# A change to a kernel

A Trainium2 kernel in raw Bass. Each change is traced through the code before it is run; then its result is given, and at the end why.

## The inputs

From the reference program:

~~~python
D_MODEL = 1024
BATCH = 1
SEQ = 256
DEPTH = 2
N_BRANCH = 4
HEAD_DIM = 64
BRANCH_WIDTH = D_MODEL // N_BRANCH
N_HEADS = BRANCH_WIDTH // HEAD_DIM
NORM_EPS = 1e-6
RW_DECAY_LORA = 64
RW_AAA_LORA = 64
RW_GATE_LORA = 128
RW_DECAY_SCALE = 0.606531
RW_LN_EPS = 64e-5
SB_BLOCK = 128
RET_CHUNK = 128
RET_GN_EPS = 1e-5
ROPE_BASE = 10000.0
CONV_WIDTH = 31
CONV_LN_EPS = 1e-5
D_FF = 2816
N_EXPERTS = 8
TOP_K = 2
D_FF_EXPERT = 1408
MOE_BLOCK = 256
RW_IN = 3 * BRANCH_WIDTH + RW_DECAY_LORA + RW_AAA_LORA + RW_GATE_LORA
SB_IN = 3 * BRANCH_WIDTH
RET_IN = 4 * BRANCH_WIDTH
CONV_IN = 2 * BRANCH_WIDTH
N_IN = RW_IN + SB_IN + RET_IN + CONV_IN
MIX_SPLITS = [RW_IN, RW_IN + SB_IN, RW_IN + SB_IN + RET_IN]
RW_SPLITS = [BRANCH_WIDTH, 2 * BRANCH_WIDTH, 3 * BRANCH_WIDTH,
             3 * BRANCH_WIDTH + RW_DECAY_LORA, 3 * BRANCH_WIDTH + RW_DECAY_LORA + RW_AAA_LORA]
RMS_EPS = 1e-6
ROPE_THETA = 500000.0
SSD_HEAD_DIM = 64
SSD_D_INNER = D_MODEL
SSD_GROUPS = 4
def setup_inputs(seed=0):
    out = dict(first_inputs(seed))
    for name, value in second_inputs(seed + 1).items():
        if name != "x":
            out[name + "_2"] = value
    return out
def setup_inputs(seed=0):
    import zlib
    import numpy as np
    out = dict(_drawn_inputs(seed))
    spreads = {}
    factors = {'rw_k_k': 3.319,
     'rw_ln_b': 8.0,
     'sb_q_norm': 2.706,
     'conv_b': 6.321,
     'conv_ln_b': 8.0,
     'even_conv_b_2': 6.727,
     'even_q_norm_2': 8.0,
     'even_k_norm_2': 8.0,
     'odd_norm_w_2': 6.285,
     'odd_q_norm_2': 8.0,
     'odd_k_norm_2': 8.0}
    for name, (base, spread) in spreads.items():
        noise = np.random.default_rng([zlib.crc32(name.encode()), seed]).standard_normal(out[name].shape)
        drawn = base * np.exp(spread * noise) if base else spread * noise
        out[name] = jnp.asarray(drawn.astype(out[name].dtype))
    for name, factor in factors.items():
        out[name] = (out[name] * factor).astype(out[name].dtype)
    return out
~~~

## The kernel

This version passes the check below. Parts that the changes do not touch are left out, as marked.

~~~python
import concourse.bass as bass
from concourse import mybir
from contextlib import ExitStack
from collections import namedtuple
import numpy as np
F = mybir.dt.float32
U32 = mybir.dt.uint32
I32 = mybir.dt.int32
R = mybir.dt.float32r
ALU = mybir.AluOpType
ACT = mybir.ActivationFunctionType
AX = mybir.AxisListType
# ... lines 13 to 128 left out
Load = namedtuple("Load", "src kt n turn place")
def piece_by_piece(w):
    fixed, experts = [], []
    for piece in loads(w)[0]:
        if piece.turn is None:
            fixed.append(piece.src[None])
        elif piece.turn == 0:
            experts.append(piece.src)
    def laid(pieces, n):
        out = np.zeros((n, len(pieces), 128, SLOT), np.float32)
        for j, z in enumerate(pieces):
# ... lines 140 to 146 left out
NARROW = 2
# ... lines 148 to 150 left out
def loads(w):
    out, at = [], {}
    def piece(name, j, src):
        at[name, j] = len(out)
        out.append(Load(src, src.shape[0] // 128, src.shape[1], None, sum(z.turn is None for z in out)))
    def expert_piece(name, j, W, r0, r1, c0, c1, turn):
        at[name, j] = len(out)
        out.append(Load(W[:, r0:r1, c0:c1], (r1 - r0) // 128, c1 - c0, turn, sum(z.turn == turn for z in out)))
    def cols(name, W, c0, c1):
        for j, c in enumerate(range(c0, c1, 256)):
            piece(name, j, W[:, c:min(c + 256, c1)])
    def mix(l):
        W = w["w_in"][l]
        cols(f"rw{l}", W, 0, 1024)
        cols(f"cf{l}", W, 2816, 3328)
        cols(f"sb{l}", W, 1024, 1792)
        cols(f"g3{l}", w["w_gate"][l, 3], 0, 1024)
# ... lines 168 to 248 left out
def build(nc, w, shapes, cst, par, xT, outT):
    ctx = ExitStack()
    with ctx:
        def sb(name, n, p=128, dt=F):
# ... lines 253 to 257 left out
        CT = {"c0": sb("c0", offsets(CONSTS["c0"])[1])}
        CT["c1"] = CT["c2"] = sb("c1", offsets(CONSTS["c1"])[1])
        P_ = sb("par", pn)
        X_ = sb("X", 2048)
        ring_at = nc.sbuf_base
        ring_ = sb("ring", RAW * SLOT)
        ring_lo = nc.alloc_sbuf_tensor_at("s_ring_lo", [128, RAW * SLOT], R, offset=ring_at)
        Hh_, Hl_, wh_ = (sb(k, n, dt=R) for k, n in (("Hh", 2048), ("Hl", 2048), ("wh", PARTS * SLOT)))
        R_ = sb("roots", 336)
        base = nc.sbuf_base
        A_ = sb("arena", ARENA)
        Z_ = nc.alloc_sbuf_tensor_at("s_arena_r", [128, ARENA], R, offset=base)
        B = [ctx.enter_context(nc.psum_tensor(f"b{i}", [128, 512], F)) for i in range(8)]
        LOADS, li = loads({k: np.broadcast_to(np.float32(0), n) for k, n in shapes.items()})
# ... lines 272 to 277 left out
        sems = {"PE": sem("tensor_done"), "V": sem("vector_done"), "A": sem("scalar_done"), "G": sem("gpsimd_done")}
# ... lines 279 to 330 left out
            at = ar.at
            return ar(*shape), Arena(at)(*shape, dt=R)
        def cut(P2, f):
            return tuple(f(z) for z in P2)
        def stt(e, out, a, s, b, o0, o1):
            return e.scalar_tensor_tensor(out=out, in0=a, scalar=s, in1=b, op0=o0, op1=o1)
        def ts(e, out, a, s1, s2, o0, o1=None):
            return e.tensor_scalar(out, a, s1, None, o0) if o1 is None else e.tensor_scalar(out, a, s1, s2, o0, o1)
        def tanh2(e, out, x, bias=0.0):
            return e.activation(out, x, ACT.Tanh, bias=bias, scale=0.5)
        def copy(e, out, x, scale=1.0):
            return e.activation(out, x, ACT.Copy, scale=scale)
        def exp(e, out, x, **k):
            return e.activation(out, x, ACT.Exp, **k)
        def root(e, x, y, a):
            ts(e, y.bitcast(I32), x.bitcast(I32), -0.5, 1595932665.0, MUL, ADD).then_inc(*up("V"))
            e.wait_ge(*now("V"))
            stt(e, a, y, -0.703952253, y, MUL, MUL).then_inc(*up("V"))
            e.wait_ge(*now("V"))
            e.tensor_tensor(a, a, x, MUL).then_inc(*up("V"))
            e.wait_ge(*now("V"))
            stt(e, y, a, 0.703952253 * 2.38924456, y, ADD, MUL).then_inc(*up("V"))
            e.wait_ge(*now("V"))
            stt(e, a, y, 0.375 ** 0.5, y, MUL, MUL).then_inc(*up("V"))
            e.wait_ge(*now("V"))
            e.tensor_tensor(a, a, x, MUL).then_inc(*up("V"))
            e.wait_ge(*now("V"))
            stt(e, a, a, -1.25 / 0.375 ** 0.5, a, ADD, MUL).then_inc(*up("V"))
            e.wait_ge(*now("V"))
            return stt(e, y, a, 1.875, y, ADD, MUL)
        def sums(e, cols_, tiles):
            for i in range(2):
                for j, s_ in enumerate(tiles):
                    last = mm(e, cols_[:, i, j, :], s_[:, 128 * i:128 * i + 128], c("blk")[:, 0:65:64], True)
            return last
        def spread(e, b, rs, js):
            for q, j in enumerate(js):
                for i in range(2):
                    for h in range(2):
                        last = mm(e, b[64 * h:64 * h + 64, T * q + 128 * i:T * q + 128 * i + 128],
                                  rs[:, i, j, h:h + 1].broadcast_to([128, 64]), ident, True)
            return last
        def factor_view(rs, n):
            return rs[1][:, 0:4 * n].rearrange("p (i j h) -> p i j h", i=2, h=2)
        def raw_of(i):
            s = i % RAW
            return ring_[:, s * SLOT:s * SLOT + LOADS[i].kt * LOADS[i].n]
        def parts_of(i):
            q, s = i % PARTS, i % RAW
            n = LOADS[i].kt * LOADS[i].n
            return wh_[:, q * SLOT:q * SLOT + n], ring_lo[:, s * SLOT:s * SLOT + n]
        def wts(i):
            return cut(parts_of(i), lambda z: z.rearrange("p (k n) -> p k n", k=LOADS[i].kt))
        def unsplit(e, i):
            e.wait_ge(landed[i % RAW], 16 * (i // RAW + 1))
            return raw_of(i).rearrange("p (k n) -> p k n", k=LOADS[i].kt)
        FIRST = li["xu", (0, 0, 1, 0)]
        HALVED = (0, 1, FIRST, li["exbc", 1])
        def in_halves(i, q, views):
            if i not in HALVED:
                return "%s", views
            n = LOADS[i].kt * LOADS[i].n // 2
            return "%s" if q else "%s half", [z[:, n * q:n * q + n] for z in views]
        def round_piece(e, i):
            if i == FIRST:
                e.wait_ge(expert_half, 16)
            else:
                e.wait_ge(landed[i % RAW], 16 * (i // RAW + 1))
            if i >= PARTS:
                e.wait_ge(*on("used", i - PARTS))
            for q in range(2 if i in HALVED else 1):
                if i == FIRST and q:
                    e.wait_ge(landed[i % RAW], 16 * (i // RAW + 1))
                round_part(e, i, q)
        def round_part(e, i, q):
            z, to = in_halves(i, q, (parts_of(i)[0], raw_of(i)))
            copy(e, to[0], to[1]).then_inc(*up("A", z % "hi", i))
        def pool_free(e):
            if now("G")[1]:
                e.wait_ge(*now("G"))
# ... lines 411 to 417 stand in the diff
            for q in range(2 if i in HALVED else 1):
                rest_part(e, i, q, engine)
        def rest_part(e, i, q, engine):
            hi, lo = parts_of(i)
            z, (l_, r_, h_) = in_halves(i, q, (lo, raw_of(i), hi))
            e.wait_ge(*on(z % "hi", i))
            e.tensor_tensor(l_, r_, h_.bitcast(F), SUB).then_inc(*up(engine, z % "lo", i))
        late_pieces = {li["xu", (0, 0, 1, h)] for h in range(2)}
        def rounds(e, i):
            for j in range(0 if i == 0 else i + AHEAD, min(i + AHEAD + 1, len(LOADS))):
                if j not in late_pieces and j not in unsplit_pieces:
                    round_piece(e, j)
        def rests(e, i):
            for j in range(0 if i == 0 else i + AHEAD, min(i + AHEAD + 1, len(LOADS))):
                if j not in pool_pieces and j not in late_pieces and j not in unsplit_pieces:
                    rest_piece(e, j, "V")
        def column_tile(e, i, b, rhs, q):
            wv, kt, n = wts(i), LOADS[i].kt, LOADS[i].n
            for k in range(kt):
                last = mm3(e, b[0:min(128, n - 128 * q), T * q:T * q + T], cut(wv, lambda z: z[:, k, 128 * q:128 * q + 128]),
                           cut(rhs, lambda z: z[:, k, :]), k == 0)
            return last
        def feature(e, i, b, rhs):
            e.wait_ge(*on("lo", i))
            for q in range(LOADS[i].n // 128):
                last = column_tile(e, i, b, rhs, q)
            last.then_inc(*up("PE", "used", i))
        def token(e, i, blk, b):
            wv, n = wts(i), LOADS[i].n
            if blk == 0:
                e.wait_ge(*on("lo", i))
            for k in range(8):
                last = mm3(e, b[:, 0:n], cut(H, lambda z: z[:, k, 128 * blk:128 * blk + 128]), cut(wv, lambda z: z[:, k, :]), k == 0)
            last.then_inc(*(up("PE", "used", i) if blk else up("PE", "half", i)))
        NORM_BANK = [B[4], B[4], B[4], B[4], B[3], B[0]]
        NORM_KEY = ["nm0", "nf0", "nm1", "nf1", "en", "on"]
        def x_done(n, j):
            return ("spread", 7, j) if n == 4 else ("added", n, j)
        def square(e, n, j):
            SQj = SQ[:, 2 * j:2 * j + 2, :]
            e.activation(SQj, X[:, 2 * j:2 * j + 2, :], ACT.Square).then_inc(*up("A", "square", n, j))
        def join_squares(e, n, j):
            e.wait_ge(*on("square", n, 0))
            e.wait_ge(*on("square", n, j))
            if j > 1:
                e.wait_ge(*on("joined", n, j - 1))
            e.tensor_tensor(SQ[:, 0:2, :], SQ[:, 0:2, :], SQ[:, 2 * j:2 * j + 2, :], ADD).then_inc(*up("V", "joined", n, j))
        def sum_squares(e, n, j):
            b = NORM_BANK[n]
            e.wait_ge(*on("square", n, j))
            if j == 0:
                e.wait_ge(*on("joined", n, 1 if n == 4 else 2))
            for i in range(2):
                for k in (2 * j, 2 * j + 1):
                    last = mm(e, b[:, 128 * i:128 * i + 128], SQ[:, k, 128 * i:128 * i + 128], c("ones"), k == 0 and i == 0)
            last.then_inc(*up("PE", "squares", n, j))
        def fill(e, b, n):
            for _ in range(n):
                mm(e, b[:, 0:128], c("ones"), ident, True)
        SUMMED = {4: (0, 2, 3)}
        def zeros_pe(e, b, n):
            e.wait_ge(warm, 1)
            for _ in range(n):
                mm(e, b[:, 0:128], WIDE[:, 0:128], WIDE[:, 0:128], True)
        def norm_pe(e, n):
            b, r = NORM_BANK[n], rt2[1][:, 0:2]
            e.wait_ge(*on("norm root", n))
            for i in range(2):
                last = mm(e, b[:, 128 * i:128 * i + 128], r[:, i:i + 1].broadcast_to([128, 128]), ident, True)
            last.then_inc(*up("PE", "norm wide", n))
        def begin_pe(e, n, pieces, between=None):
            for z, (i, b) in enumerate(pieces):
                wv = wts(i)
                e.wait_ge(*on("lo half" if i in HALVED else "lo", i))
                for k in range(8):
                    if i in HALVED and k == 4:
                        e.wait_ge(*on("lo", i))
                    if between and z == 0 and k == 2:
                        between()
                    if (z, k) == {0: (1, 2), 4: (1, 2), 2: (1, 0)}.get(n, (0, 7)):
# ... lines 498 to 552 left out
        def by_pairs(e, i, b, rhs, ready):
            wv = wts(i)
            e.wait_ge(*on("lo", i))
            for k in range(8):
                if k % 2 == 0:
                    e.wait_ge(*ready[k // 2])
                for q in range(LOADS[i].n // 128):
                    last = mm3(e, b[:, T * q:T * q + T], cut(wv, lambda z: z[:, k, 128 * q:128 * q + 128]), cut(rhs, lambda z: z[:, k, :]), k == q == 0)
            last.then_inc(*up("PE", "used", i))
        ar = Arena(0)
        pz = ar(8, T + 1)
        M = ar(8, T)
        merged = [ar(2, T) for _ in range(2)]
        own = ar.at
        MP = two_parts(Arena(own), 8, T)
        sq_qk, sq_v = ar(4, T), ar(2, T)
        sub1 = Arena(ar.at, ar.at + 1792)
        two_at = sub1.hi
        rqk, rv, rg = (Arena(two_at + o)(n, T) for o, n in ((0, 4), (4 * T, 2), (6 * T, 2)))
        cab = rqk
        sub2 = Arena(two_at + 4 * T, two_at + 8 * T)
        sub3 = Arena(two_at + 8 * T, two_at + 12 * T)
        rw = Arena(sub3.hi)
        rp = Arena(rw.lo)(8, T)
        Gm, Ym, AR = rw(2, 4, 256), rw(2, 4, 64), rw(2, 4, 2, 64)
        bz_at = rw.at
        rd = Arena(bz_at)(8, T)
        rw = Arena(bz_at + 8 * T)
        nb = rw(4)
        sig, aa, cum, kk, rtmp, bon, gg = (rw(2, T) for _ in range(7))
        Pp, Pi, Pm = rw(2, T), rw(2, T), rw(2, T)
        om, St = rw(2), rw(2, 128)
        la = Arena(rw.lo + 8 * T + 512)
        lw, lam, lg = la(256), la(256), la(256)
        pzf = pz.rearrange("p a b -> p (a b)")
        tok = [pzf[:, 512 * j:512 * j + 512].rearrange("p (a b) -> p a b", a=2) for j in range(3)]
        BV = [cum, sq_qk[:, 0:2, :], rqk[:, 0:2, :], cab[:, 0:2, :]]
        BP = [two_parts(Arena(at), 2, T) for at in (bz_at, sub1.lo, sub3.lo, sub2.lo)]
        s_tmp = Arena(sub1.lo)(4, T)
        s_w = [Arena(sub1.lo + 4 * T + 384 * m)(384) for m in range(2)]
        s_u = [s_tmp.rearrange("p a b -> p (a b)")[:, 512 * m:512 * m + 384] for m in range(2)]
        r_tm, r_t2 = (Arena(sub3.lo + 2 * T * m)(2, T) for m in range(2))
        r_u = [z.rearrange("p a b -> p (a b)")[:, 0:384] for z in (r_tm, r_t2)]
        c_up = Arena(sub2.lo)(2, 286)
        m3 = lambda z: z.rearrange("p a b c -> p (a b) c")
        h8 = lambda z: z.rearrange("p a b -> p (a b)").rearrange("p (a b) -> p a b", a=8)
        Xm, Tm, Am, Ym8 = h8(Arena(bz_at)(2, T)), h8(Pi), h8(Pm), m3(Ym)
        eight = lambda b: b[:, :].rearrange("p (a n) -> p a n", a=8)
        ch = lambda z: z.rearrange("p t (c n) -> p t c n", c=4)
        rtc = [z[:, 80:82] for z in rt_]
        def bank_of(u):
            return B[u] if u < 4 else B[u - 47] if u >= 47 else B[u % 2]
        def need_bank(e, l, u):
            if 4 <= u < 6:
                e.wait_ge(*on("ev", l, u - 4))
            elif 6 <= u < 47:
                e.wait_ge(*on("ev", l, u - 2))
            elif u in (47, 48):
                e.wait_ge(*on("ev", l, 46 if u == 47 else 45))
            elif u >= 49:
                e.wait_ge(*on("branch", l, 1))
        MERGES = [(i, u) for i in (1, 2, 0) for u in range(4)]
        def bulk_pe(e, l):
            def one(name, j, u):
                p = li[f"{name}{l}", j]
                need_bank(e, l, u)
                e.wait_ge(*on("lo", p))
                column_tile(e, p, bank_of(u), H, 0)
                yield
                column_tile(e, p, bank_of(u), H, 1).then_inc(*up("PE", "used", p))
            def tokens(name, j, u):
                p = li[f"{name}{l}", j]
                for i in range(2):
                    need_bank(e, l, u + i)
                    token(e, p, i, bank_of(u + i))
                    if i == 0:
                        yield
            def branch(i, j, f, b):
                p, j0 = (li[f"b{i}{l}", 0], 256 * f) if i == 3 else (li[f"b{i}{l}", f], 0)
                wv = wts(p)
                if j == 0:
                    e.wait_ge(*on("branch lo", l, i))
                e.wait_ge(*on("lo", p))
                for q in range(2):
                    for k in range(2):
# ... lines 638 to 649 stand in the diff
                        last = mm(e, b[:, T * q:T * q + T], wv[:, k, 128 * q:128 * q + 128], M[:, k, :], k == 0)
# ... lines 651 to 656 stand in the diff
            for i in range(2):
                need_bank(e, l, 8 + i)
                for k in range(8):
                    last = mm(e, bank_of(8 + i)[:, 0:256], M[:, k, 128 * i:128 * i + 128], wv[:, k, :], k == 0)
# ... lines 661 to 667 stand in the diff
                if f == 0:
                    fill(e, bank_of(14), 11)
                last = branch(3, f, f, bank_of(14 + f))
                last.then_inc(*(up("PE", "used", li[f"b3{l}", 0]) if f == 3 else up("PE", "b3", l, f)))
                if f % 2:
                    yield
            for j in range(2):
                yield from one("rt", j, 18 + j)
                yield
            yield from tokens("rt", 2, 20)
            yield
            yield from one("rt", 3, 22)
            yield
            for n, (i, f) in enumerate(MERGES):
                yield from one(f"g{i}", f, 23 + 2 * n)
                need_bank(e, l, 24 + 2 * n)
                branch(i, f, f, bank_of(24 + 2 * n)).then_inc(*up("PE", "used", li[f"b{i}{l}", f]))
                yield
        def bulk_act(e, l):
            def out(name, j, u, dst):
                p = li[f"{name}{l}", j]
                rounds(e, p)
                yield
                e.wait_ge(*on("used", p))
                copy(e, dst, two(bank_of(u))).then_inc(*up("A", "ev", l, u))
            def tokens(name, j, u, dst):
                p = li[f"{name}{l}", j]
                rounds(e, p)
                for i in range(2):
                    if i:
                        yield
                    e.wait_ge(*on(("half", "used")[i], p))
                    copy(e, dst[:, i, :], bank_of(u + i)[:, 0:T]).then_inc(*up("A", "ev", l, u + i))
            def round_branch(i):
                e.wait_ge(*on("branch", l, i))
                copy(e, BP[i][0], BV[i]).then_inc(*up("A", "branch hi", l, i))
            for j in range(2):
                yield from out("cf", j, 4 + j, cab[:, 2 * j:2 * j + 2, :])
                yield
            for j in range(2):
                yield from out("sb", j, 6 + j, sq_qk[:, 2 * j:2 * j + 2, :])
                yield
            yield from tokens("sb", 2, 8, sq_v)
            yield
            for j in range(4):
                p = li[f"g3{l}", j]
                rounds(e, p)
                yield
                e.wait_ge(*on("used", p))
                tanh2(e, M[:, 2 * j:2 * j + 2, :], two(bank_of(10 + j))).then_inc(*up("A", "ev", l, 10 + j))
                yield
            round_branch(3)
            rounds(e, li[f"b3{l}", 0])
            yield
            yield
            e.wait_ge(*on("used", li[f"b3{l}", 0]))
            for j in range(2):
                yield from out("rt", j, 18 + j, rqk[:, 2 * j:2 * j + 2, :])
                yield
            yield from tokens("rt", 2, 20, rv)
            yield
            yield from out("rt", 3, 22, rg)
            yield
            for n, (i, f) in enumerate(MERGES):
                v, Mo = merged[n % 2], M[:, 2 * f:2 * f + 2, :]
                if f == 0:
                    round_branch(i)
                p = li[f"g{i}{l}", f]
                rounds(e, p)
                yield
                if n < 11:
                    rounds(e, p + 1)
                e.wait_ge(*on("used", p))
                if n >= 2:
                    e.wait_ge(*on("merged", l, n - 2))
                tanh2(e, v, two(bank_of(23 + 2 * n))).then_inc(*up("A", "ev", l, 23 + 2 * n))
                if i == 0:
                    e.wait_ge(*on("merged", l, n))
                    copy(e, MP[0][:, 2 * f:2 * f + 2, :], Mo, scale=0.5).then_inc(*up("A", "MP hi", l, f))
                if n == 11:
                    rounds(e, p + 1)
                yield
        def bulk_dve(e, l):
# ... lines 751 to 753 left out
            for name, n in (("cf", 2), ("sb", 3), ("g3", 4)):
# ... lines 755 to 760 left out
            for f in range(4):
                Mo = M[:, 2 * f:2 * f + 2, :]
                e.wait_ge(*(on("used", li[f"b3{l}", 0]) if f == 3 else on("b3", l, f)))
                stt(e, Mo, Mo, 1.0, two(bank_of(14 + f)), ADD, MUL).then_inc(*up("V", "ev", l, 14 + f))
# ... lines 765 to 770 left out
            for n, (i, f) in enumerate(MERGES):
# ... lines 772 to 781 left out
                stt(e, v, v, 1.0, two(bank_of(24 + 2 * n)), ADD, MUL).then_inc(*up("V", "ev", l, 24 + 2 * n))
# ... lines 783 to 875 left out
        def conf_pe(e, l):
# ... lines 877 to 905 left out
            for pair in range(2):
                e.wait_ge(*(on("ret out", l, 0) if pair else on("rotated", l, 2)))
                for k0, q0, at in ((0, 0, 0), (128, 128, 256)):
                    for m, rr in enumerate(HALVES):
# ... lines 910 to 916 left out
                for blk, at, n in ((0, 0, 256), (1, 128, 128)):
                    for m, rr in enumerate(HALVES):
# ... lines 919 to 922 left out
            yield from head_norm_pe(e, ("ret", l), rqk[:, 0:2, :], r_tm, rt_, b2, b)
# ... lines 924 to 949 left out
        def conf_dve(e, l):
# ... lines 951 to 998 left out
            for pair in range(2):
# ... lines 1000 to 1002 left out
                for m, bz_ in enumerate((b2, b)):
# ... lines 1004 to 1009 left out
            yield from head_norm_dve(e, ("ret", l), y, r_tm, rt_, b2, b, 1e-5)
# ... lines 1011 to 1041 left out
        def rwkv_pe(e, l):
# ... lines 1043 to 1073 left out
            for n, (s_, b) in enumerate(((v, b6), (sig, b7), (aa, b6))):
# ... lines 1075 to 1085 left out
            for q in range(4):
# ... lines 1087 to 1091 left out
                for h2 in range(2):
                    for s_, z in ((0, sig), (1, aa)):
                        for hh, rows in enumerate(HALVES):
# ... lines 1095 to 1119 left out
            for q in range(4):
# ... lines 1121 to 1128 left out
                if q:
# ... lines 1130 to 1132 left out
                    last.then_inc(*up("PE", "from state", l, q))
# ... lines 1134 to 1155 left out
            yield from head_norm_pe(e, ("rwkv", l), cum, rtmp, rt3, b6, b7)
# ... lines 1157 to 1216 left out
        def rwkv_dve(e, l):
# ... lines 1218 to 1308 left out
            for q in range(4):
                hs = HALVES[q % 2]
                W = rtmp[hs, 0, :]
                if q:
                    e.wait_ge(*on("from state", l, q))
# ... lines 1314 to 1328 left out
            yield from head_norm_dve(e, ("rwkv", l), cum, rtmp, rt3, b6, b7, 64e-5)
# ... lines 1330 to 1347 left out
        def mix_pe(e, l):
# ... lines 1349 to 1355 left out
            for j in range(4):
                need_bank(e, l, 47 + j)
# ... lines 1358 to 1530 left out
        def up_act(e, seq, ring, s, tmp, hid, before_hid):
# ... lines 1532 to 1534 left out
            m = LOADS[p].n // 128
# ... lines 1536 to 1549 left out
        def up_dve(e, seq, ring, s, tmp, hid, before_hid):
# ... lines 1551 to 1553 left out
            m = LOADS[p].n // 128
# ... lines 1555 to 1630 left out
        HALF = PACKED | {(NARROW, 0)}
# ... lines 1632 to 1635 left out
        unit = {x: t for t, x in enumerate(UNITS)}
        GROUP_OF = {p: g for g, ps in enumerate(GROUPS) for p in ps}
        half_units = [t for t, (p, ch, s) in enumerate(UNITS) if (p, s) in HALF]
# ... lines 1639 to 1652 left out
        def turn_jobs(p):
# ... lines 1654 to 1658 left out
            if p > DENSE:
                for s in range(SETS[p - 1]):
                    out[s if p < 8 else 4].append(("turn", p - 1, 2, s))
                for f, i in enumerate((7, 8, 9, 9) if p == 8 else (8, 9, 11, 12)):
                    out[i].append(("scatter", p - 1, f))
            if DENSE <= p < 8:
                for s in range(SETS[p]):
                    out[9 + s if p > DENSE else 11].append(("turn", p, 0, s))
                    out[15 if p == NARROW else 14 + s].append(("turn", p, 1, s))
# ... lines 1668 to 1673 left out
        def job_bank(job):
            if job[0] == "tokens":
                return B[6 + job[1]]
            return B[6] if job[0] in ("turn", "wide") or job[0] == "scatter" and job[1] == 7 and job[2] % 2 else B[7]
        def job_end(job):
            if job[0] == "turn" and job[1] == NARROW or job[0] == "gather" and job[1] == GROUP_OF[NARROW]:
                return {"turn": "hid hi", "gather": "slot hi"}[job[0]], *job[1:]
            return {"turn": "hid lo", "scatter": "spread", "gather": "slot lo", "place": "PT", "tokens": "token lo", "wide": "gates wide"}[job[0]], *job[1:]
# ... lines 1682 to 1800 left out
        def places_dve(e, g):
# ... lines 1802 to 1805 left out
            for blk in range(2):
                for n, p in enumerate(GROUPS[g]):
# ... lines 1808 to 1840 left out
        def gather_act(e, g, jj, b):
            n_ = PLACES[g]
            e.wait_ge(*on("gathered", g, jj))
            to = n_H if g == GROUP_OF[NARROW] else m_H[g % 2][0]
# ... lines 1845 to 1866 left out
        def turn_hidden_act(e, p, ch, s, b):
# ... lines 1868 to 1870 left out
            to = n_hid if p == NARROW else m_hid[s][0]
# ... lines 1872 to 1895 left out
        def expert_up_pe(e, p, ch, k, h):
            i = li["xu", (p, ch, k, h)]
            width, g = CHUNKS[ch][1], GROUP_OF[p]
            if p == NARROW:
# ... lines 1900 to 1903 left out
            if ch == 0 and k == 1:
                e.wait_ge(*on("slot hi" if p == NARROW else "slot lo", g, 2 * h + 1))
            for s in range(SETS[p]):
# ... lines 1907 to 1912 left out
                for kk in range(4):
                    if p == NARROW:
# ... lines 1915 to 1926 left out
        def expert_down_pe(e, p, half, j):
            i = li["xd", (p, half, j)]
            if p == NARROW:
# ... lines 1930 to 1933 left out
            for s in range(SETS[p]):
                b = down_bank(p, half, s)
                if half == 0:
                    e.wait_ge(*on("hid hi" if p == NARROW else "hid lo", p, j, s))
# ... lines 1938 to 1940 left out
                for k in range(4 * j, min(4 * j + 4, 11)):
                    if p == NARROW:
# ... lines 1943 to 2049 left out
        def moe_pe(e):
# ... lines 2051 to 2053 left out
            for p in range(9):
                jobs = turn_jobs(p)
                for i in range(STEPS):
# ... lines 2057 to 2061 left out
                    for job in jobs[i] if (p, i) != (8, 9) else ():
                        e.wait_ge(*on(*JOB_BEFORE[job]))
                        do = {"turn": turn_hidden_pe, "scatter": scatter_pe, "gather": gather_pe, "place": place_pe, "tokens": tokens_pe,
# ... lines 2065 to 2070 left out
        def moe_act(e):
# ... lines 2072 to 2076 left out
            for p in range(9):
                jobs = turn_jobs(p)
                for i in range(STEPS):
# ... lines 2080 to 2114 left out
                    for job in jobs[i]:
# ... lines 2116 to 2119 left out
                        elif job[0] == "turn":
# ... lines 2121 to 2148 left out
        def moe_dve(e):
# ... lines 2150 to 2154 left out
            for p in range(9):
# ... lines 2156 to 2158 left out
                for i in range(STEPS):
# ... lines 2160 to 2191 left out
                    for job in jobs[i]:
# ... lines 2193 to 2196 left out
                        elif job[0] == "turn":
# ... lines 2198 to 2207 left out
        def moe_pool(e):
            for p in range(8):
                for half in range(2 if p != NARROW else 0):
# ... lines 2211 to 2238 left out
        def turn_pe(e, name, n, b, tmps):
            for s in range(n + 1):
                if s:
# ... lines 2242 to 2246 left out
                    mm(e, b[:, 0:T], c("pp"), tmps[(s - 1) % 2][1], True).then_inc(*up("PE", "turn", name, s - 1))
                yield
        def turn_dve(e, name, n, b, tmps, raw):
            cos, sin, piece_ = {"even": (c("cpe"), c("spe"), "eqk"), "odd": (c("cp"), c("sp"), "oqk")}[name]
            gains = {"even": ("eqn", "ekn"), "odd": ("oqn", "okn")}[name]
            for s in range(n + 1):
# ... lines 2253 to 2260 left out
                if s:
                    e.wait_ge(*on("turn", name, s - 1))
# ... lines 2263 to 2265 left out
        def keys_pe(e, name, n, firsts):
            e.wait_ge(*on("factors", name))
            for k, j in enumerate(firsts):
# ... lines 2269 to 2272 left out
        def keys_dve(e, name, firsts, raw):
            for k, j in enumerate(firsts):
# ... lines 2275 to 2283 left out
        def attend_pe(e, name, cases, z):
            for t in range(len(cases) + 2):
# ... lines 2286 to 2304 left out
                if t >= 2:
                    case = cases[t - 2]
                    if name == "eo" and t in (2, 6):
                        for k, z_ in enumerate(v_in):
# ... lines 2309 to 2311 left out
                    for hh in range(2):
                        e.wait_ge(*on("weights by key", name, t - 2, hh))
                        e.wait_ge(*on("one over sum", name, t - 2, hh))
# ... lines 2315 to 2318 left out
                    for n, (val, at, w_, to) in enumerate(case.vals):
# ... lines 2320 to 2323 left out
        def attend_dve(e, name, cases, z):
            for t in range(len(cases) + 2):
                if t < len(cases):
                    case, m = cases[t], z.m[t % 2]
                    e.wait_ge(*on("scores", name, t))
                    for hh in range(2):
# ... lines 2330 to 2335 left out
                        for k, (at, n) in enumerate(case.sums):
# ... lines 2337 to 2352 left out
                if t < len(cases):
                    m = z.m[t % 2]
                    for hh in range(2):
                        e.wait_ge(*on("weights", name, t, hh))
                        e.reciprocal(m[:, 2, hh, :], m[:, 1, hh, :]).then_inc(*up("V", "one over sum", name, t, hh))
# ... lines 2358 to 2365 left out
        def attend_act(e, name, cases, z):
            for t in range(len(cases) + 2):
                if t < len(cases):
                    case, m = cases[t], z.m[t % 2]
                    for hh in range(2):
                        v = z.v[t % 2][hh]
                        e.wait_ge(*on("top", name, t, hh))
                        for k, (at, n) in enumerate(case.sums):
# ... lines 2374 to 2483 left out
        def dil_pe(e):
            for u, (name, j, i) in enumerate(DIL):
# ... lines 2486 to 2497 left out
                column_tile(e, p, b, H, 1).then_inc(*up("PE", "used", p))
# ... lines 2499 to 2503 left out
        def dil_act(e):
            for u, (name, j, i) in enumerate(DIL):
# ... lines 2506 to 2537 left out
        def dil_dve(e):
            for u, (name, j, i) in enumerate(DIL):
# ... lines 2540 to 2554 left out
        def ssd_pe(e):
# ... lines 2556 to 2565 left out
            for n, src in enumerate((dtT, cs)):
# ... lines 2567 to 2714 left out
        def even_out_pe(e):
            e.wait_ge(*on("attended", "eo", 5))
            e.wait_ge(*on("out", li["eg", 1]))
            yield from out_pe(e, "eo", even_part, 12, e_out)
# ... lines 2719 to 2882 left out
        def oddp_pe(e):
            for u, (name, j) in enumerate(ODDP[3:], 3):
# ... lines 2885 to 2900 left out
                    column_tile(e, p, b, H, 1).then_inc(*up("PE", "used", p))
# ... lines 2902 to 2906 left out
        def oddp_act(e):
            for u, (name, j) in enumerate(ODDP[3:], 3):
# ... lines 2909 to 2924 left out
        def oddp_dve(e):
            for u, (name, j) in enumerate(ODDP[3:], 3):
# ... lines 2927 to 2940 left out
        def odd_out_pe(e):
# ... lines 2942 to 2944 left out
            yield from out_pe(e, "oo", odd_part, 8, B[4:8])
# ... lines 2946 to 3009 left out
        def sync_program(e):
# ... lines 3011 to 3016 left out
            for i, piece in enumerate(LOADS):
                if i == 0:
                    continue
                if piece.turn is not None and piece.turn not in who:
                    e.wait_ge(*on("experts known"))
                    who[piece.turn] = e.value_load(m_int[0:1, RANK[piece.turn]:RANK[piece.turn] + 1], min_val=0, max_val=7)
# ... lines 3023 to 3038 left out
                if piece.turn is None:
                    src = fixed_w[piece.place]
                else:
                    src = expert_w[bass.ds(who[piece.turn], 1), piece.place].rearrange("x p n -> p (x n)")
# ... lines 3043 to 3064 left out
def kernel(**inputs):
    import concourse.bacc as _bacc
    from concourse.bass_utils import run_bass_kernel_spmd as _run
# ... lines 3068 to 3079 left out
~~~

## The check

Each version is built for the chip and then run in the instruction-level simulator with its race detector on. The run must end, and the outputs must be finite and agree with the reference within bounds. A version can fail by a data race, a semaphore race, a deadlock, NaN or inf, wrong values, a read of memory that it has not written, or a refusal by the build. The simulator fills memory that was never written with NaN and refuses most reads of bytes that still belong to an earlier tile.

## Change 1, to the kernel above

~~~diff
--- before.py
+++ after.py
@@ -411,7 +411,7 @@
         odd_late = [li["og", 2], li["og", 3]] + [li["oo.2", j] for j in range(4)]
         even_late = [li["eg", 0], li["eg", 1]] + [li["eo.2", j] for j in range(6)]
         pool_pieces = {li["xd", (p, half, 2)] for p in range(8) for half in range(2) if p != NARROW}
-        unsplit_pieces = {j for j, piece in enumerate(LOADS) if piece.turn == NARROW} | {li[f"sb{l}", j] for l in range(2) for j in range(3)}
+        unsplit_pieces = {j for j, piece in enumerate(LOADS) if piece.turn == NARROW} | {li[f"{name}{l}", j] for l in range(2) for name, n in (("cf", 2), ("sb", 3), ("g3", 1)) for j in range(n)}
         def rest_piece(e, i, engine):
             if engine == "G":
                 pool_free(e)
@@ -638,12 +638,9 @@
                         last = mm3(e, b[:, T * q:T * q + T], cut(wv, lambda z: z[:, k, j0 + 128 * q:j0 + 128 * q + 128]),
                                    cut(BP[i], lambda z: z[:, k, :]), k == 0)
                 return last
-            for j in range(2):
-                yield from one("cf", j, 4 + j)
-                yield
-            for j in range(2):
-                p, b = li[f"sb{l}", j], bank_of(6 + j)
-                need_bank(e, l, 6 + j)
+            def plain(name, j, u):
+                p, b = li[f"{name}{l}", j], bank_of(u)
+                need_bank(e, l, u)
                 wv = unsplit(e, p)
                 for q in range(2):
                     for k in range(8):
@@ -651,6 +648,8 @@
                     if q == 0:
                         yield
                 last.then_inc(*up("PE", "used", p))
+            for name, j, u in (("cf", 0, 4), ("cf", 1, 5), ("sb", 0, 6), ("sb", 1, 7)):
+                yield from plain(name, j, u)
                 yield
             p = li[f"sb{l}", 2]
             wv = unsplit(e, p)
@@ -661,7 +660,7 @@
                 last.then_inc(*up("PE", "used" if i else "half", p))
                 yield
             for j in range(4):
-                yield from one("g3", j, 10 + j)
+                yield from one("g3", j, 10 + j) if j else plain("g3", 0, 10)
                 yield
             for f in range(4):
                 need_bank(e, l, 14 + f)
~~~

### Trace

1. The diff, hunk by hunk.
- Hunk 1 widens `unsplit_pieces` from `sb{l}` 0..2 to also hold `cf{l}` 0 and 1 and `g3{l}` 0, for l = 0, 1. It touches `rounds`, `rests`, the `wh_` slots and the ring slots.
- Hunk 2 removes `one("cf", ...)` and turns the `sb` loop body into a generator `plain(name, j, u)`, used for units 4, 5, 6 and 7. Banks are `bank_of(u)` = B[0], B[1], B[0], B[1]. Operands become raw ring weights and `M`.
- Hunk 3 sends `g3` piece 0, unit 10, through `plain`. Pieces 1..3 stay with `one`.

2. Set membership. `cols(f"cf{l}", W, 2816, 3328)` gives 512 columns, so two pieces, j = 0, 1. `cols(f"g3{l}", ..., 0, 1024)` gives four pieces. `mix` appends rw 0..3, cf 4..5, sb 6..8, g3 9..12 for the first layer. The new set adds 4, 5 and 9 there, and the matching ones in layer 1. The keys exist. The comprehension `for l ... for name, n ... for j in range(n)` binds `n` before use, and the f-string sees both names.

3. Are the added pieces still split by anyone? In `rounds`, `if j not in late_pieces and j not in unsplit_pieces` now skips 4, 5 and 9; in `rests` the same test skips them on V. Pool pieces are `xd` only. Neither ACT nor V then writes `wh_` or `ring_lo` for them through these two loops. That matters because `parts_of` puts lo on top of the raw words (`ring_lo` is allocated at `ring_at`), so a surviving rest would destroy what `plain` reads. `bulk_act.out("cf", ...)` calls only `rounds(e, p)`, which concerns p + AHEAD, and keeps `on("used", p)`. The body of `bulk_dve` at 755 to 760 is left out; its loop header already lists cf, sb and g3 together.

4. Is some wait left on a "hi" or "lo" that no longer occurs? Printed waits on "lo" for mix pieces are in `one`, `token`, `feature`, `by_pairs`, `begin_pe` and `branch`. cf and g3 0 no longer go through `one`. `HALVED` is (0, 1, FIRST, `exbc` 1), with neither 4, 5 nor 9 in it. `g3` 1, 2 and 3 keep their rounding and their `one`. No printed wait is orphaned.

5. `wh_` slot reuse. Piece i rounds into slot i % PARTS after `e.wait_ge(*on("used", i - PARTS))`. When i - PARTS is 9 the wait is still met, because `plain` ends with `last.then_inc(*up("PE", "used", p))`. The wait is stronger than needed, since 9 never used `wh_`. The older occupant of that slot, rw 3, has its "used" earlier on PE. The Trainium skill says matmuls complete in program order, so a later PE count covers it.

6. Ring arrival. `unsplit` waits `landed[i % RAW]` for 16 * (i // RAW + 1), the same value `round_piece` would have awaited on ACT. The semaphore is one per slot. The Trainium skill's warning is that two DMAs in flight on one semaphore let partial increments satisfy a wait. Can two loads of one slot be in flight? The sync waits at 3023 to 3038 are left out, but a slot's next load overwrites bytes that PE reads, and "used" still marks the last read. For sb pieces the raw words already are the PE's operand under that same scheme. PE itself now observes the landing before issuing its reads.

7. Shapes. cf and g3 pieces have 1024 rows, so kt = 8 and n = 256; `unsplit` gives [128, 8, 256] float32. `wv[:, k, 128 * q:128 * q + 128]` for q = 0, 1 stays within 256. `M[:, k, :]` is [128, 256] for k = 0..7. The output `b[:, T * q:T * q + T]` with T = 256 covers columns 0..255 and 256..511, exactly one 2 KiB bank. Both operands are fp32, not a mix of F and R.

8. Accumulation. q = 0 runs k = 0..7 with start at k = 0; then q = 1 starts, clearing the bank's bits. By the PSUM rules only bits are cleared, and the q = 0 group is already complete, so its data stands. In between comes a `yield`, where other PE generators run on other banks; the rwkv and conf banks printed are b6, b7, b2 and b, while this is B[0] or B[1]. `one` had the same yield between its tiles.

9. Bank reuse. Unit 4: `need_bank` waits `on("ev", l, 0)`; unit 5 `ev 1`; unit 6 `ev 4`; unit 7 `ev 5`; unit 10 `ev 8`. `plain` calls `need_bank(e, l, u)` with the same u. ACT reads the bank after `on("used", p)` and then raises ev u. Order holds.

10. Is `M` what `H` represents, and is it complete at unit 4? The earliest reader used to be unit 6, with cf's `on("lo", p)` before it on PE. That V count covered prior V work and is now removed. What remains is the rw units before, which contract `H` over all eight k, and `need_bank`'s wait on `ev 0`, a V write after rw piece 0 was fully used. If `H` is the two-part form of `M`, the lo part is `M` minus hi, so a PE wait for `H`'s lo follows every write of `M`. The norm lines are left out. The printed support is that `sb` uses `M` while `cf` uses `H` from the same `w_in[l]`, with one normalised input, and that the fp32 product needs no rounding of either side.

11. Is `M` overwritten before unit 10 has read it? The printed writers in the bulk are `tanh2(e, M[:, 2 * j:2 * j + 2, :], ...)`, for j = 0 after `on("used", g3 0)`. `plain("g3", 0, 10)` signals that only on its last matmul, q = 1, k = 7, so all reads of M[:, 0:8] are finished. For j = 1 the wait is `used` of g3 1, later still. Pieces 1..3 read `H`, so the destruction of `M[:, 0:2]` does not reach them. Had g3 1 been plain it would have read tanh output; only j = 0 is. The V update of `Mo` comes after `b3`, later again.

12. Generator form. `yield from one(...) if j else plain(...)` parses as `yield from (A if j else B)`. Both generators yield once, so the loop has two yields per piece, as before. `for name, j, u in (...)`: `yield from plain` then `yield`, again two each. Pacing against `bulk_act`, with `rounds`, yield, wait, yield, is unchanged. `p` inside `plain` is local; the following `p = li[f"sb{l}", 2]` is set anew.

13. Deadlock? PE at cf 0 waits on landing of piece 4 and, in `need_bank`, on `ev 0`, and PE no longer waits on ACT and V for the piece. Waits were removed or replaced by earlier ones, and no new cycle appears.

14. Weighing. The riskiest new accesses are the reads of `M` at units 4 and 10. Unit 10 closes by the `on("used", p)` before `tanh2`; unit 4 rests on the rw pieces' prior waits on `H`, whose lines are partly left out. Numerically full fp32 replaces the three-product split. The forecast is a pass.

Verdict before the run: it passes the check (chance of passing: 86 in 100).

### Result

The version passed the check.

## Why change 1 passed

A near version failed with a data race:

~~~text
RaceCondition: Single-core race (core 0)
READ(s_arena) without proper synchronization with prior op WRITE(s_arena) which is Activation instruction #61, but this READ is only synchronized with Activation instructions through #60.
Prior Instruction I-17955 : ACT Activation wait:S[tensor_done]>=36 out=[dt.float32@s_arena_set+2056:[[24072, 128], [1, 512]]] in=[dt.float32@b0_set:[[512, 128], [1, 512]], 0, 0.5, 0] func=ActivationFunctionType.Tanh  update:S[scalar_done]++1
[cut]
~~~

From that version to this one:

~~~diff
--- before.py
+++ after.py
@@ -412,5 +412,5 @@
         even_late = [li["eg", 0], li["eg", 1]] + [li["eo.2", j] for j in range(6)]
         pool_pieces = {li["xd", (p, half, 2)] for p in range(8) for half in range(2) if p != NARROW}
-        unsplit_pieces = {j for j, piece in enumerate(LOADS) if piece.turn == NARROW} | {li[f"{name}{l}", j] for l in range(2) for name, n in (("sb", 3), ("g3", 4)) for j in range(n)}
+        unsplit_pieces = {j for j, piece in enumerate(LOADS) if piece.turn == NARROW} | {li[f"{name}{l}", j] for l in range(2) for name, n in (("cf", 2), ("sb", 3), ("g3", 1)) for j in range(n)}
         def rest_piece(e, i, engine):
             if engine == "G":
@@ -639,7 +639,4 @@
                                    cut(BP[i], lambda z: z[:, k, :]), k == 0)
                 return last
-            for j in range(2):
-                yield from one("cf", j, 4 + j)
-                yield
             def plain(name, j, u):
                 p, b = li[f"{name}{l}", j], bank_of(u)
@@ -652,6 +649,6 @@
                         yield
                 last.then_inc(*up("PE", "used", p))
-            for j in range(2):
-                yield from plain("sb", j, 6 + j)
+            for name, j, u in (("cf", 0, 4), ("cf", 1, 5), ("sb", 0, 6), ("sb", 1, 7)):
+                yield from plain(name, j, u)
                 yield
             p = li[f"sb{l}", 2]
@@ -664,5 +661,5 @@
                 yield
             for j in range(4):
-                yield from plain("g3", j, 10 + j)
+                yield from one("g3", j, 10 + j) if j else plain("g3", 0, 10)
                 yield
             for f in range(4):
~~~

The place most easily broken is `M`. `plain` reads `M[:, k, :]` for all eight k, while `bulk_act` writes the gate result over the same array with `tanh2(e, M[:, 2 * j:2 * j + 2, :], two(bank_of(10 + j)))`. For j = 0 that write follows `e.wait_ge(*on("used", p))`, and `plain` raises "used" only on its last matmul, so piece 0 has finished reading. Pieces 1 to 3 must not read `M` after it; `yield from one("g3", j, 10 + j) if j else plain("g3", 0, 10)` sends them to `H`.

The near version ran `plain("g3", j, 10 + j)` for every j. Its message names a Tanh into `s_arena` at offset 2056, which is 8 × 257, the start of `M` after `pz`, with 512 elements, `M[:, 0:2, :]`, read from bank b0, the bank of unit 10. The reading instruction is not shown; it is likely a matmul of g3 piece 1. Making that read wait for the write would not have helped, since it would then find tanh output; wrong values were not run.

The deciding rule comes from code and message: `M` serves as normed input only until the first gate's tanh. The cf pieces run before that write.

On a chip. No chip run of this version is shown, and a pass in the simulator leaves that open.

The trace in hindsight. The forecast was right. Step 11 decided it: it placed the first overwrite of `M` after "used" of g3 piece 0, and said "Had g3 1 been plain it would have read tanh output; only j = 0 is", which is the near version's fault. The piece numbers in step 2 (the order inside `mix` is printed, its call is not), the sync waits in step 6 and the completeness of `M` at unit 4 in step 10 rested on left-out lines. The pass settles, for the simulator, that `M` is ready at unit 4 and that no left-out wait on "hi" or "lo" was orphaned.

To carry over. When matmuls are moved from a split copy to the original array, find the first instruction that reuses the original's memory and check that every moved read is issued before it and is waited for by it.
